# A change to a kernel

A Trainium2 kernel in raw Bass. Each change is traced through the code before it is run; then its result is given, and at the end why.

## The inputs

From the reference program:

~~~python
D_MODEL = 1024
BATCH = 1
SEQ = 512
DEPTH = 2
N_MIXERS = 2
N_DIFF_LAYERS = (DEPTH + 1) // 2
N_SWA_LAYERS = DEPTH // 2
DIFF_HEADS = 8
DIFF_HEAD_DIM = D_MODEL // DIFF_HEADS // 2
DIFF_Q_BLOCK = 128
SWA_Q_HEADS = 16
SWA_KV_HEADS = 4
SWA_GROUP = SWA_Q_HEADS // SWA_KV_HEADS
SWA_HEAD_DIM = D_MODEL // SWA_Q_HEADS
WINDOW = 128
SWA_BLOCK = WINDOW
ROPE_DIM = 64
ROPE_THETA = 10000.0
D_FF = 2816
CONV_WIDTH = 3
PLE_DIM = 256
EPS = 1e-6
DEPTH_2 = 1
CONV_CH = D_MODEL // 2
CONV_WIDTH_2 = 31
N_HEADS = 8
HEAD_DIM = 64
ATTN_WIDTH = N_HEADS * HEAD_DIM
D_FF_2 = ((8 * D_MODEL // 3 + 255) // 256) * 256
Q_BLOCK = 128
COL_SIZES = (2 * CONV_CH,
             ATTN_WIDTH,
             ATTN_WIDTH,
             ATTN_WIDTH,
             N_HEADS,
             D_MODEL,
             D_MODEL)
IN_COLS = sum(COL_SIZES)
COL_SPLITS = tuple(int(s) for s in np.cumsum(COL_SIZES)[:-1])
_drawn_inputs = setup_inputs
def setup_inputs(seed=0):
    out = dict(first_inputs(seed))
    for name, value in second_inputs(seed + 1).items():
        if name != "x":
            out[name + "_2"] = value
    return out
def setup_inputs(seed=0):
    import zlib
    import numpy as np
    out = dict(_drawn_inputs(seed))
    spreads = {}
    factors = {'ple_norm': 5.292,
     'swa_sinks': 8.0,
     'ffn_conv_b': 3.106,
     'g_mix_2': 5.589,
     'b_dw_2': 4.161,
     'g_conv_ln_2': 22.287,
     'b_conv_ln_2': 23.206,
     'g_q_2': 8.0,
     'g_k_2': 8.0,
     'g_ffn_2': 10.949}
    for name, (base, spread) in spreads.items():
        noise = np.random.default_rng([zlib.crc32(name.encode()), seed]).standard_normal(out[name].shape)
        drawn = base * np.exp(spread * noise) if base else spread * noise
        out[name] = __import__('jax').numpy.asarray(drawn.astype(out[name].dtype))
    for name, factor in factors.items():
        out[name] = (out[name] * factor).astype(out[name].dtype)
    return out
~~~

## The kernel

This version passes the check below. Parts that the changes do not touch are left out, as marked.

~~~python
from contextlib import ExitStack
import numpy as np
import concourse.bass as bass
from concourse import mybir
ALU = mybir.AluOpType
ACT = mybir.ActivationFunctionType
F32 = mybir.dt.float32
F32R = mybir.dt.float32r
I32 = mybir.dt.int32
AX = mybir.AxisListType.X
P = 128
T = 512
# ... lines 13 to 20 left out
BANKS = 7
EPS = 1e-6
# ... lines 23 to 27 left out
QSCALE = 64.0 ** -0.5
NEG = -1e30
STAGES = [("qk1a", 2, 2), ("v1", 8, 8), ("qk1", 14, 14), ("o1", 8, 8)]
# ... lines 31 to 40 left out
STAGE_BANKS = {"qk1a": (4, 5), "v1": (0, 1, 2, 3, 6, 2, 3, 0), "qk1": (1, 0),
# ... lines 42 to 46 left out
for _name, _ns, _nt in STAGES:
# ... lines 48 to 50 left out
    _banks = STAGE_BANKS.get(_name, (0, 1, 2, 3))
# ... lines 52 to 57 left out
JOIN_SLAB, JOIN_TILE = {}, {}
# ... lines 59 to 68 left out
    PCOLS[_name] = (_c, _c + _n)
    _c += _n
NPAR = _c
# ... lines 72 to 78 stand in the diff
def constants():
    c = np.zeros((P, NCON), np.float32)
    i = np.arange(P)
    def put(name, a):
        c[:, CCOLS[name][0]:CCOLS[name][1]] = a
    put("ident", np.eye(P))
    put("before", np.where(i[None, :] >= i[:, None], 0, NEG))
# ... lines 86 to 92 stand in the diff
        minus[r, h] = minus[32 + r, h] = -1
    put("minus", minus)
    inv = np.float32(10000.0) ** (-np.arange(0, 64, 2, dtype=np.float32) / np.float32(64))
    put("freq", inv.astype(np.float32)[i % 32][:, None])
    put("sign", np.where(i % 64 < 32, -1, 1)[:, None])
    return c
class Own:
    def __init__(self, eng, sem):
        self.eng, self.sem, self.n = eng, sem, 0
    def step(self, ins):
        ins.then_inc(self.sem, 1)
        self.n = self.n + 1
    def wait(self):
        self.eng.wait_ge(self.sem, self.n)
# ... lines 107 to 120 left out
def tile_of(stage, i, j):
    banks = STAGE_BANKS.get(stage, (0, 1, 2, 3))
    bank = banks[j % len(banks)]
    earlier = sum(banks[t % len(banks)] == bank for t in range(j))
    return bank, BEFORE[stage][bank] + earlier + i
def build(nc, xT, pT, posd, wts, par, con, lamd, outT):
    ctx = ExitStack()
    with ctx:
        def sb(name, shape, dt=F32):
            return ctx.enter_context(nc.sbuf_tensor(name, shape, dt))
        def sem(name):
            return ctx.enter_context(nc.semaphore(name))
# ... lines 133 to 142 left out
        R = sb("R", [P, T])
        acc = sb("acc", [P, T])
        sq = sb("sq", [P, 2, T])
# ... lines 146 to 149 left out
        con_sb = sb("con_sb", [P, NCON])
# ... lines 151 to 156 left out
        nmax = sb("nmax", [P, 8])
# ... lines 158 to 160 left out
        sum1 = sb("sum1", [P, 32])
        epsq = sb("epsq", [P, 32])
# ... lines 163 to 169 left out
        eps = sb("eps", [P, 1])
        gfm = sb("gfm", [P, KC])
        credit = sb("credit", [P, BANKS + 2])
        PS = ctx.enter_context(nc.psum_tensor("PS", [P, 8, T], F32))
# ... lines 174 to 185 left out
        def ccon(name, a=0, b=None):
            o, e = CCOLS[name]
            return con_sb[:, o + a:(e if b is None else o + b)]
# ... lines 189 to 193 left out
        ident = f32(identR)
        one = ccon("ones")
        ones = one.broadcast_to((P, P))
# ... lines 197 to 213 left out
        tile_free = [sem(f"tile_free{n}") for n in range(BANKS)]
# ... lines 215 to 226 left out
        score_done, max_ready, exp_ready, prob_ready = (
            sem("score_done"), sem("max_ready"), sem("exp_ready"), sem("prob_ready"))
        trans_done, pthi_ready, pt_ready, pv_done, o_ready = (
# ... lines 230 to 236 stand in the diff
            sem("mid_ready"), sem("conv_done"), sem("silu_ready"), sem("act_ready"),
            sem("ahi_ready"), sem("act_split"))
        phi_ready, p_split = sem("phi_ready"), sem("p_split")
# ... lines 240 to 266 left out
        PAIRS = {1: 8, 2: 8, 3: 4}
# ... lines 268 to 291 left out
                              3: (2 * p + r // 2, r % 2, 2)}[kind]
            return (t, part, parts) if t < NPROJ[kind] and part >= 0 else None
        PROJ = {1: "qk1", 2: "kq2", 3: "qk3"}
# ... lines 295 to 309 stand in the diff
            p = piece(kind, g)
            return p[0] if p and p[1] == p[2] - 1 else None
        def probs(kind):
            return prob3 if kind == 3 else prob
        def place_of(kind, t):
            if kind == 1:
                return t + 2, (t // 2 + 1) % 2, t % 2
            if kind == 2:
                return QT0[2] + 2 + t, t % 2 if t else 1, 0 if t else 1
            return QT0[3] + t, (t // 2) % 2, t % 2
# ... lines 320 to 336 left out
        def _(sp):
            def load(s, slot, freed):
                if freed is not None:
# ... lines 340 to 346 left out
            for m in range(KC):
                bank, before = tile_of("down2.2", m // 4, m % 4)
                sp.wait_ge(tile_free[bank], before + 2)
# ... lines 350 to 361 left out
        def _(pe):
            def mm(out, w, x, start, stop):
                return pe.matmul(out, w, x, start=start, stop=stop)
# ... lines 365 to 370 left out
            def open_tile(stage, i, j):
                bank, before = tile_of(stage, i, j)
                pe.wait_ge(tile_free[bank], before + 1)
# ... lines 374 to 456 left out
            def project_qk(stage, norm, t, part=0, parts=1):
                hi, lo, _ = split_of(norm)
                s, slot, _ = slab_of(stage, 0, t)
                out = PS[:, tile_of(stage, 0, t)[0], :]
# ... lines 461 to 468 left out
            def first_pair(stage, norm, meanwhile=None):
                hi, lo, ready = split_of(norm)
                for k in range(KC):
# ... lines 472 to 474 left out
                    for t in range(2):
# ... lines 476 to 480 left out
                        last = mm3(PS[:, tile_of(stage, 0, t)[0], :], whi[:, slot, c],
                                   wlo[:, slot, c], hi[:, k, :], lo[:, k, :], k == 0, k == KC - 1)
                        if k == KC - 1:
                            last.then_inc(slab_done, 1 + (t == 1 and meanwhile is not None))
            def all_values(kind):
                stage = f"v{kind}"
                for t in range(4, 8) if kind == 1 else range(4):
                    bank, before = tile_of(stage, 0, t)
                    pe.wait_ge(tile_free[bank], before + 2)
            def scores(kind, g):
# ... lines 491 to 496 left out
                if g == {2: 1, 3: 0}.get(kind):
# ... lines 498 to 501 left out
                    if kind == 3 and j == 0:
                        pe.wait_ge(cc_ready, 1)
# ... lines 504 to 511 stand in the diff
                        pe.wait_ge(tile_free[bank], before + 2)
                    rows, cols = slice(64 * s, 64 * s + 64), slice(qb * P, qb * P + P)
                    keys = slice(first * P, (first + nb) * P)
                    out = PS[:, score_bank(kind, n), 0:nb * P]
                    last = mm3(out, qkhi[rows, b, 0, cols], qklo[rows, b, 0, cols],
                               qkhi[rows, kb, 1, keys], qklo[rows, kb, 1, keys], True, kind == 1)
# ... lines 518 to 522 left out
                for s, out in enumerate(outs):
                    rows = slice(64 * s, 64 * s + 64)
                    if kind == 3:
                        h = 2 * j + s
                        mm(out, minusR[rows, h:h + 1].broadcast_to((64, P)), cc[rows, keys], False, False)
                for u in range(2):
                    for s, out in enumerate(outs):
                        rows = slice(64 * s, 64 * s + 64)
# ... lines 531 to 534 left out
                        last = mm(blocks, con[rows, 0, :], con[rows, c:c + len(masks), :], False, u == 1)
                        if u == 1:
                            last.then_inc(score_done, 1)
            def transposes(kind, g):
# ... lines 539 to 541 left out
                for s in range(HP[kind]):
# ... lines 543 to 547 left out
                    for k in range(nb):
                        last = pe.transpose(PS[:, 2 + n % 2, k * P:k * P + P],
                                            source[:, k * P:k * P + P], ident)
                    last.then_inc(trans_done, 1)
            def outputs(kind, g):
# ... lines 553 to 571 left out
                for n, (k, a, b, s) in enumerate(work):
                    head = {1: j, 2: 2 * (j // 4) + s, 3: 2 * j + s}[kind]
                    r, c = row_of(kind, g, s, k), (a - q0) * P
                    xs = [keys_of(buf, kind, g)[:, r, c:c + (b - a) * P] for buf in (pthi, ptlo)]
# ... lines 576 to 600 stand in the diff
                    scores(kind, 0)
                for t, part, parts in begin:
                    project_qk(PROJ[kind], norm, t, part, parts)
                    if kind == 3 and part == 0:
                        head_sums(2)
                if kind == 2:
                    scores(kind, 1)
                if kind == 3:
# ... lines 609 to 616 stand in the diff
                        t, part, parts = piece(kind, g)
# ... lines 618 to 629 stand in the diff
            def head_sums(t):
                bank, _ = tile_of(*qk3(t))
                pe.wait_ge(hsq_ready, t + 1)
                for b in range(TB):
                    last = mm(PS[:, bank, 2 * b:2 * b + 2], sq[:, t % 2, b * P:b * P + P], ccon("heads"),
                              True, True)
                last.then_inc(hsum_done, 1)
            def head_spread(t):
                bank, _ = tile_of(*qk3(t))
                pe.wait_ge(hinv_ready, t + 1)
                for b in range(TB):
                    for s in range(2):
                        one_head = hinv[:, t % 2, 2 * b + s:2 * b + s + 1].broadcast_to((P, 64))
                        last = mm(PS[64 * s:64 * s + 64, bank, b * P:b * P + P], one_head, ident, True, True)
# ... lines 644 to 671 left out
            norm_sum("attn0")
            values("v1", "attn0", 4, T, (1,), halfway=lambda: spread_norm("attn0"))
            values("v1", "attn0", 4, T, (2, 3))
# ... lines 675 to 681 stand in the diff
            embedding(0)
            first_pair("kq2a", "attn1", lambda: values("v2", "attn1", 2, 256, (0,), tell=False))
            norm_sum("attn1")
# ... lines 685 to 698 left out
            pe.wait_ge(tile_free[6], 3)
# ... lines 700 to 719 left out
            def mean():
                for c in range(CT):
                    pe.wait_ge(taps_done, c + 1)
                    last = mm(PS[:, 5, :], ones, cvo[:, c, :], c == 0, c == CT - 1)
# ... lines 724 to 765 left out
        def _(act):
# ... lines 767 to 776 left out
            def freed(stage, i, j):
                bank, before = tile_of(stage, i, j)
                act.wait_ge(tile_free[bank], before + 2)
            def square_and_high(norm, m, slot):
                n = NORMS.index(norm)
                c = KC * n + m
                if norm in GAIN:
                    name, col = GAIN[norm]
                    act.activation(chunks(Bhi[BUF[norm]])[:, m, :], X[:, m, :], ACT.Copy,
                                   scale=gain(name, col, m)).then_inc(xhi_ready, 1)
                if not (n == 0 and m < 2):
                    act.wait_ge(sq_used, c - 1)
                act.activation(sq[:, slot, :], X[:, m, :], ACT.Square).then_inc(sq_ready, 1)
# ... lines 790 to 844 left out
            def q_high(n, b, which):
                act.wait_ge(rope_ready, n + 1)
                act.activation(qkhi[:, b, which, :], qraw[:, n % 2, :], ACT.Copy,
                               scale=(QSCALE, 1.0)[which]).then_inc(qhi_ready, 1)
            def exps(kind, g):
                for s in range(2):
# ... lines 851 to 856 left out
                    total = sum1[:, g:g + 1] if kind == 1 and s == 0 else rsum[:, n % 4:n % 4 + 1]
                    act.activation(probs(kind)[:, 2 * (g % 2) + s, 0:nb * P],
                                   PS[:, score_bank(kind, n), 0:nb * P], ACT.Exp,
                                   bias=nmax[:, n % 4:n % 4 + 1], accum_out=total)\
                       .then_inc(exp_ready, 1)
# ... lines 862 to 880 left out
            def output_square(h):
                act.wait_ge(o_ready, h + 1)
                if h >= 2:
# ... lines 884 to 894 stand in the diff
                   .then_inc(ohi_ready, 1)
            def attention(kind):
                steps = 4 * PAIRS[kind]
# ... lines 898 to 902 left out
                for g in range(steps):
                    begun, halfway = finished(kind, g - 1), finished(kind, g - 2)
                    if g + 1 < steps:
                        exps(kind, g + 1)
                    if kind == 3 and begun is not None:
                        head_square(begun)
                    if kind == 3 and halfway is not None:
                        head_high(halfway)
                    prob_high(kind, g)
                    if kind < 3 and begun is not None:
                        q_high(*place_of(kind, begun))
                    if kind == 2:
                        for c in OSPLIT.get(g, ()):
                            output_high(OA, c)
                    if g % 4 == 0 and g:
                        evacuate(kind, g // 4 - 1)
# ... lines 919 to 925 stand in the diff
                    if kind == 3 and begun is not None:
                        head_root(begun)
                    done = finished(kind, g)
                    if done is not None and kind < 3:
                        swap_halves(PROJ[kind], done, place_of(kind, done)[0])
                    if done is not None and kind == 3:
                        used(*qk3(done))
                evacuate(kind, PAIRS[kind] - 1)
            def output_high(src, c):
                hi = pthi[:, c, :] if src is OA3 else chunks(Bhi[0])[:, c, :]
                act.wait_ge(o_ready, (OP0[3] if src is OA3 else OP0[2]) + c + 1)
                act.activation(hi, src[:, c, :], ACT.Copy).then_inc(ohi_ready, 1)
            def feed_forward(l, last=False):
                root(f"ffn{l}")
                n0 = l * FC
                for p, n in enumerate(PARTS):
                    stage = f"up{l}.{p}"
                    def body(i):
                        for pair in range(2):
                            q = PART0[p] + 2 * i + pair
                            for u in range(2):
                                used(stage, i, 2 * pair + u)
                                if l < 2:
                                    freed(stage, i, 2 * pair + u)
                                    act.activation(cv[:, 2 * pair + u, :], us[:, 2 * pair + u, :],
                                                   ACT.Identity, scale=conv_w[:, l, 1, u, bass.ds(q, 1)],
# ... lines 952 to 969 left out
            def embedding(l, nxt):
                for q in range(2):
                    used(f"pp{l}", 0, q)
                    for m in range(4):
                        bank, _ = tile_of(f"pp{l}", 0, 4 * q + m)
                        act.activation(pp[:, 4 * q + m, :], PS[:, bank, :], ACT.Copy)\
                           .then_inc(tile_free[bank], 1)
# ... lines 977 to 997 left out
            act.dma_start(con_sb[:, :], con).then_inc(con_in, 16)
# ... lines 999 to 1016 left out
            values("v1", (1,), 4, T)
            swap_halves("qk1", 0, 2)
# ... lines 1019 to 1024 stand in the diff
            residual("o1", "ffn0")
            fetch_p(0)
# ... lines 1027 to 1040 left out
            q_high(*place_of(2, 0))
# ... lines 1042 to 1049 left out
            for m in range(KC):
                act.wait_ge(sq_used, KC * NORMS.index("mix") + m - 1)
                act.activation(sq[:, m % 2, :], X[:, m, :], ACT.Square, scale=cpar("final_norm", m))\
# ... lines 1053 to 1056 left out
            act.activation(mixc[:, :], mixc[:, :], ACT.Sqrt).then_inc(root_ready, 2)
# ... lines 1058 to 1067 left out
            own.wait()
            own.step(act.activation(frow[:, 1, :], frow[:, 1, :], ACT.Exp, scale=-1.0))
            own.wait()
            act.activation(frow[:, 1, :], frow[:, 1, :], ACT.Ln, bias=1.0).then_inc(f_exp, 1)
            def head_square(t):
# ... lines 1073 to 1075 left out
                act.activation(sq[:, t % 2, :], qraw3[:, t % 2, :], ACT.Square).then_inc(hsq_ready, 1)
            def head_root(t):
# ... lines 1078 to 1081 left out
                act.activation(hinv[:, t % 2, :], PS[:, bank, 0:2 * TB], ACT.Sqrt, scale=1.0 / 64,
                               bias=eps[:, 0:1]).then_inc(hroot_ready, 1)
            def head_high(t):
                _, b, u = place_of(3, t)
                bank, before = tile_of(*qk3(t))
                act.wait_ge(tile_free[bank], before + 2)
# ... lines 1088 to 1126 left out
            for c in range(CT):
# ... lines 1128 to 1130 left out
                act.activation(sq[:, c % 2, :], cvo[:, c, :], ACT.Square).then_inc(csq_ready, 1)
# ... lines 1132 to 1140 left out
            for c in range(CT):
                act.wait_ge(cn_ready, c + 1)
                own.step(act.activation(cvo[:, c, :], cvo[:, c, :], ACT.Silu,
                                        scale=cpar("g_ln", c), bias=cpar("b_ln", c)))
            own.wait()
# ... lines 1146 to 1160 left out
        def _(dve):
            own = Own(dve, dve_step)
            tt, stt, ts = dve.tensor_tensor, dve.scalar_tensor_tensor, dve.tensor_scalar
            def done(stage, i, j):
                dve.wait_ge(slab_done, slab_of(stage, i, j)[0] + 1)
            def scaled(out, stage, i, j):
                bank, _ = tile_of(stage, i, j)
                tt(out, PS[:, bank, :], R[:, :], ALU.mult).then_inc(tile_free[bank], 1)
# ... lines 1169 to 1176 left out
            def add_square(norm, m, slot):
                c = KC * NORMS.index(norm) + m
                dve.wait_ge(sq_ready, c + 1)
                tt(acc[:, :], acc[:, :], sq[:, slot, :], ALU.add).then_inc(sq_used, 1)
# ... lines 1181 to 1184 left out
            def clear_sum():
                own.step(dve.memset(acc[:, :], 0.0))
                own.wait()
            def factor(norm):
                n = NORMS.index(norm)
                dve.wait_ge(root_ready, n + 1)
                dve.reciprocal(rcol[:, :], rootc[:, :]).then_inc(rcol_ready, 1)
                dve.wait_ge(rspread, n + 1)
                dve.tensor_copy(R[:, :], PS[:, 7, :]).then_inc(r_ready, 1)
# ... lines 1194 to 1200 left out
            def residual(stage, norm):
                if norm:
                    clear_sum()
                def body(i):
                    for j in range(4):
                        m = 4 * i + j
                        done(stage, i, j)
                        bank, before = tile_of(stage, i, j)
                        tt(X[:, m, :], X[:, m, :], PS[:, bank, :], ALU.add)\
                            .then_inc(tile_free[bank], 1)
# ... lines 1211 to 1213 left out
            def values_low(stage, halves, width):
                n0 = {"v1": 0, "v2": 2 * TB, "v3": 3 * TB}[stage]
                for hf in halves:
                    for t in range(TB):
# ... lines 1218 to 1232 left out
                        ins.then_inc(tile_free[bank], 1)
# ... lines 1234 to 1239 left out
            def rope(stage, t, n):
                bank, before = tile_of(stage, 0, t)
                b = n % 2
                dve.wait_ge(swap_ready, n + 1)
                if n >= 2:
                    dve.wait_ge(q_ready, n - 1)
                    dve.wait_ge(qhi_ready, n - 1)
                tt(qraw[:, b, :], PS[:, bank, :], rC, ALU.mult).then_inc(tile_free[bank], 1)
                own.step(tt(swap[:, b, :], swap[:, b, :], rS, ALU.mult))
                own.wait()
                dve.wait_ge(tile_free[bank], before + 2)
                tt(qraw[:, b, :], qraw[:, b, :], swap[:, b, :], ALU.add).then_inc(rope_ready, 1)
# ... lines 1252 to 1255 left out
            def maxima(kind, g):
                nb = band(kind, g % 4)[1]
                for s in range(2):
                    n = SC0[kind] + 2 * g + s
                    dve.wait_ge(score_done, n + 1)
                    src, c = PS[:, score_bank(kind, n), 0:nb * P], n % 4
                    if kind == 2:
                        own.step(dve.tensor_reduce(nmax[:, 4 + c:5 + c], src, AX, ALU.max,
                                                   negate=True))
                    else:
                        dve.tensor_reduce(nmax[:, c:c + 1], src, AX, ALU.max, negate=True)\
                            .then_inc(max_ready, 1)
                if kind == 2:
                    own.wait()
                    c = (SC0[2] + 2 * g) % 4
                    h = head_of(g // 4, 0)
                    minus_sinks = nsink[:, h:h + 5:4]
                    tt(nmax[:, c:c + 2], nmax[:, 4 + c:6 + c], minus_sinks, ALU.min)\
                        .then_inc(max_ready, 2)
                    dve.wait_ge(max_ready, SC0[2] + 2 * g + 2)
                    tt(sdiff[:, c:c + 2], nmax[:, c:c + 2], minus_sinks, ALU.subtract)\
                        .then_inc(sdiff_ready, 1)
            def normalise(kind, g):
# ... lines 1279 to 1281 left out
                dve.wait_ge(exp_ready, n + 2)
                if kind == 2:
                    dve.wait_ge(sink_ready, g + 1)
                    own.step(tt(rsum[:, c:c + 2], rsum[:, c:c + 2], rsum[:, 4 + c:6 + c], ALU.add))
                    own.wait()
                if kind == 1:
                    own.step(dve.reciprocal(rinv[:, c + 1:c + 2], rsum[:, c + 1:c + 2]))
                    own.wait()
                    own.step(stt(rinv[:, c:c + 1], sum1[:, g:g + 1], lam[:, 5:6], rinv[:, c + 1:c + 2],
                                 ALU.mult, ALU.mult))
                    own.wait()
                    stt(pr[:, b + 1, :], pr[:, b + 1, :], rinv[:, c:c + 1], pr[:, b, :],
                        ALU.mult, ALU.add).then_inc(prob_ready, 1)
                else:
                    own.step(dve.reciprocal(rinv[:, c:c + 2], rsum[:, c:c + 2]))
                    own.wait()
# ... lines 1298 to 1308 left out
            def norm_output(h):
                dve.wait_ge(obc_done, h + 1)
                tt(OA[:, h, :], OA[:, h, :], PS[:, spread_bank(h), :], ALU.mult).then_inc(onorm_ready, 1)
            def normed_low(h):
                dve.wait_ge(ohi_ready, h + 1)
                stt(chunks(Blo[0])[:, h, :], OA[:, h, :], gs[:, 0:1], f32(chunks(Bhi[0])[:, h, :]),
# ... lines 1315 to 1324 stand in the diff
                dve.wait_ge(ohi_ready, OP0[3 if src is OA3 else 2] + c + 1)
                tt(lo, src[:, c, :], f32(hi), ALU.subtract).then_inc(o_split, 1)
            def attention(kind):
                steps = 4 * PAIRS[kind]
                if kind == 2:
                    maxima(kind, 1)
                if kind == 3:
                    maxima(kind, 0)
                    head_norm(2)
                if kind > 1:
                    normalise(kind, 0)
                for g in range(steps):
# ... lines 1337 to 1347 stand in the diff
                    if kind == 3 and begun is not None:
                        head_scaled(begun)
                    if kind == 3 and halfway is not None:
                        if g:
                            head_norm(halfway)
                        head_low(halfway)
# ... lines 1354 to 1368 stand in the diff
            def feed_forward(l):
                factor(f"ffn{l}")
                n0 = l * FC
                for p, n in enumerate(PARTS):
                    stage = f"up{l}.{p}"
                    def body(i):
                        for pair in range(2):
# ... lines 1376 to 1379 left out
                            if l < 2:
                                for u in range(2):
                                    c, x = cv[:, 2 * pair + u, :], us[:, 2 * pair + u, :]
                                    dve.wait_ge(mid_ready, 2 * (n0 + q) + u + 1)
                                    own.step(stt(c[:, 1:T], x[:, 0:T - 1], conv_w[:, l, 0, u, bass.ds(q, 1)],
                                                 c[:, 1:T], ALU.mult, ALU.add))
                                    own.wait()
                                    stt(c[:, 0:T - 1], x[:, 1:T], conv_w[:, l, 2, u, bass.ds(q, 1)],
                                        c[:, 0:T - 1], ALU.mult, ALU.add).then_inc(conv_done, 1)
# ... lines 1389 to 1392 left out
                            else:
                                g, v = cv[:, 2 * pair, :], us[:, 2 * pair + 1, :]
                                bank, before = tile_of(stage, i, 2 * pair + 1)
                                dve.wait_ge(tile_free[bank], before + 2)
                            own.wait()
# ... lines 1398 to 1412 left out
            def embedding(l, nxt):
                factor(f"ple{l}")
                clear_sum()
                for m in range(KC + 2):
# ... lines 1417 to 1419 left out
                    if 1 <= m <= KC:
# ... lines 1421 to 1423 left out
                        own.wait()
                        tt(X[:, c, :], X[:, c, :], PS[:, 7, :], ALU.add).then_inc(ple_added, 1)
                    if m >= 2:
                        dve.wait_ge(ple_added, KC * l + m - 1)
                        low_and_add(nxt, m - 2, m % 2)
# ... lines 1429 to 1435 stand in the diff
            own.step(tt(gfm[:, :], cpar("final_norm", 0, KC), cpar("g_mix", 0, KC), ALU.mult))
            own.step(ts(nsink[:, :], cpar("sinks", 0, 16), -1.0, None, ALU.mult))
# ... lines 1438 to 1442 left out
            dve.tensor_copy(constR[:, :, :], con_sb[:, 0:3 * P].rearrange("p (n c) -> p n c", n=3))\
               .then_inc(consts_ready, 1)
            for r in (0, 64):
                dve.tensor_copy(constS[r:r + 64, :, :], con_sb[64 - r:128 - r, 0:3 * P]
                                .rearrange("p (n c) -> p n c", n=3)).then_inc(swapped_ready, 1)
            dve.tensor_copy(minusR[:, :], con_sb[:, CCOLS["minus"][0]:CCOLS["minus"][1]])\
# ... lines 1449 to 1454 left out
            own.wait()
            own.step(ts(A[:, 1, :], A[:, 1, :], ccon("freq"), None, ALU.mult))
            own.wait()
            own.step(ts(A[:, 3, :], A[:, 1, :], 1.0 / (2 * np.pi), MAGIC, ALU.mult, ALU.add))
            own.wait()
            own.step(ts(A[:, 3, :], A[:, 3, :], MAGIC, None, ALU.subtract))
            own.wait()
            c1 = 6.28125
            c2 = float(np.float32(int((2 * np.pi - c1) * 2 ** 20) / 2 ** 20))
            c3 = 2 * np.pi - c1 - c2
            for c in (c1, c2, c3):
                own.step(stt(A[:, 1, :], A[:, 3, :], -c, A[:, 1, :], ALU.mult, ALU.add))
                own.wait()
            own.step(ts(A[:, 1, :], A[:, 1, :], float(np.float32(3.1415925)),
                        float(np.float32(-3.1415925)), ALU.min, ALU.max))
            own.wait()
            own.step(ts(A[:, 2, :], A[:, 1, :], -1.0, None, ALU.mult))
            own.wait()
            own.step(tt(A[:, 2, :], A[:, 1, :], A[:, 2, :], ALU.max))
            own.wait()
            own.step(ts(A[:, 2, :], A[:, 2, :], -1.0, np.pi / 2, ALU.mult, ALU.add))
# ... lines 1476 to 1479 left out
            own.wait()
            dve.tensor_reduce(lam[:, 0:2], M, AX, ALU.add).then_inc(consts_ready, 1)
# ... lines 1482 to 1484 left out
            own.wait()
            own.step(ts(lam[:, 5:6], lam[:, 4:5], -LAM_INIT, None, ALU.add))
# ... lines 1487 to 1489 left out
            own.step(ts(sinT[:, :], sinT[:, :], ccon("sign"), None, ALU.mult))
            own.wait()
            def rope_tables():
                own.step(tt(rC, cosT[:, :], R[:, :], ALU.mult))
                own.step(tt(rS, sinT[:, :], R[:, :], ALU.mult))
                own.wait()
            rope_tables()
            for t in range(2):
                rope("qk1a", t, t)
# ... lines 1499 to 1501 left out
            maxima(1, 0)
            normalise(1, 0)
            values_low("v1", (1,), T)
            rope("qk1", 0, 2)
# ... lines 1506 to 1511 stand in the diff
            for h in (6, 7):
                normed_low(h)
# ... lines 1514 to 1519 left out
            for t in range(2):
                rope("kq2a", t, QT0[2] + t)
# ... lines 1522 to 1524 left out
            maxima(2, 0)
            rope("kq2", 0, QT0[2] + 2)
# ... lines 1527 to 1534 left out
            own.step(dve.memset(R[:, :], 0.0))
            own.wait()
            for m in range(KC):
                c = KC * NORMS.index("mix") + m
                dve.wait_ge(sq_ready, c + 1)
                tt(R[:, :], R[:, :], sq[:, m % 2, :], ALU.add).then_inc(sq_used, 1)
                dve.wait_ge(sq_used, c + 1)
            def mix_factors():
                dve.wait_ge(ss_done, NORMS.index("mix") + 1)
                own.step(ts(mixc[:, 0:TB], PS[:, 7, TB:2 * TB], 1.0 / D, None, ALU.mult))
                own.step(ts(mixc[:, TB:2 * TB], PS[:, 7, 0:TB], 1.0 / D, EPS, ALU.mult, ALU.add))
                own.wait()
                stt(mixc[:, 0:TB], mixc[:, TB:2 * TB], EPS, mixc[:, 0:TB], ALU.mult, ALU.add)\
                    .then_inc(mixc_ready, 1)
                dve.wait_ge(root_ready, NORMS.index("mix") + 1)
                dve.reciprocal(mixc[:, :], mixc[:, :]).then_inc(rcol_ready, 2)
                dve.wait_ge(rspread, NORMS.index("mix"))
                dve.tensor_copy(R[:, :], PS[:, 7, :]).then_inc(r_ready, 1)
# ... lines 1553 to 1574 left out
            def gate_a(q):
                b = 3 * (q % 2)
                dve.wait_ge(asig_ready, q + 1)
                bank, before = tile_of("a3", 0, 2 * q)
                dve.wait_ge(tile_free[bank], before + 2)
# ... lines 1580 to 1591 left out
            def head_scaled(t):
# ... lines 1593 to 1596 left out
                tt(qraw3[:, t % 2, :], PS[:, bank, :], R[:, :], ALU.mult).then_inc(rope_ready, 1)
            dve.wait_ge(f_done, 1)
            own.step(tt(frow[:, 0, :], PS[0:8, 6, :], R[0:8, :], ALU.mult))
            own.wait()
            own.step(ts(frow[:, 0, :], frow[:, 0, :], cpar("b_forget")[0:8], None, ALU.add))
            own.wait()
# ... lines 1603 to 1610 left out
            own.wait()
            own.step(dve.memset(frow[:, 1, :], 1.0))
            own.wait()
# ... lines 1614 to 1616 left out
            def head_inverse(t):
                dve.wait_ge(hroot_ready, t + 1)
                dve.reciprocal(hinv[:, t % 2, :], hinv[:, t % 2, :]).then_inc(hinv_ready, 1)
            def head_norm(t):
# ... lines 1621 to 1623 left out
                tt(qraw3[:, t % 2, :], qraw3[:, t % 2, :], PS[:, bank, :], ALU.mult)\
                    .then_inc(tile_free[bank], 1)
# ... lines 1626 to 1658 left out
            def gate_attention(q):
                done("ao3", 0, q)
                for m in (2 * q, 2 * q + 1):
                    bank, _ = tile_of("ao3", 0, m)
                    tt(G[:, m, :], G[:, m, :], PS[:, bank, :], ALU.mult).then_inc(tile_free[bank], 1)
# ... lines 1664 to 1671 left out
            def join_conv(q):
                done("gc3", 0, JOIN_SLAB["conv", q])
                for u in range(2):
                    m = 2 * q + u
                    dve.wait_ge(sig_ready, 3 * KC + m + 1)
                    bank, before = tile_of("gc3", 0, JOIN_TILE["conv", q] + u)
                    t = t6[:, m % 6, :]
                    tt(t, t, PS[:, bank, :], ALU.mult).then_inc(tile_free[bank], 1)
                    dve.wait_ge(tile_free[bank], before + 2)
                    tt(G[:, m, :], G[:, m, :], t, ALU.add).then_inc(a_ready, 1)
# ... lines 1682 to 1697 left out
            own.wait()
# ... lines 1699 to 1707 left out
            own.wait()
# ... lines 1709 to 1715 left out
def slabs_of(inputs):
    out = np.empty((SLABS, P, D), np.float32)
    at = [0]
    def put(a):
        out[at[0]] = a.reshape(P, -1)
        at[0] += 1
    def tiles(w, cols, nk=KC, rows=None):
# ... lines 1723 to 1795 left out
def small_parameters(inputs):
    out = np.empty((P, NPAR), np.float32)
    def put(name, a):
        lo, hi = PCOLS[name]
        out[:, lo:hi] = a.reshape(P, hi - lo)
# ... lines 1801 to 1844 left out
~~~

## The check

Each version is built for the chip and then run in the instruction-level simulator with its race detector on. The run must end, and the outputs must be finite and agree with the reference within bounds. A version can fail by a data race, a semaphore race, a deadlock, NaN or inf, wrong values, a read of memory that it has not written, or a refusal by the build. The simulator fills memory that was never written with NaN and refuses most reads of bytes that still belong to an earlier tile.

## Change 1, to the kernel above

~~~diff
--- before.py
+++ after.py
@@ -72,7 +72,7 @@
 CCOLS = {}
 _c = 0
 for _name, _n in (("ident", P), ("before", P), ("after", P), ("ones", 1), ("heads", 2),
-                  ("pick", 16), ("minus", 8), ("freq", 1), ("sign", 1)):
+                  ("minus", 8), ("freq", 1), ("sign", 1)):
     CCOLS[_name] = (_c, _c + _n)
     _c += _n
 NCON = _c
@@ -86,7 +86,6 @@
     put("after", np.where(i[None, :] <= i[:, None], 0, NEG))
     put("ones", 1)
     put("heads", i[:, None] // 64 == np.arange(2)[None, :])
-    put("pick", np.arange(16)[None, :] == 7)
     minus = np.zeros((P, 8))
     for h in range(8):
         r = 64 * (h % 2) + h
@@ -230,7 +229,7 @@
             sem("trans_done"), sem("pthi_ready"), sem("pt_ready"), sem("pv_done"), sem("o_ready"))
         osq_ready, osum_done, oroot_ready, orinv_ready = (
             sem("osq_ready"), sem("osum_done"), sem("oroot_ready"), sem("orinv_ready"))
-        epsq_ready = sem("epsq_ready")
+        ovar_ready = sem("ovar_ready")
         obc_done, onorm_ready, ohi_ready, o_split = (
             sem("obc_done"), sem("onorm_ready"), sem("ohi_ready"), sem("o_split"))
         mid_ready, conv_done, silu_ready, act_ready, ahi_ready, act_split = (
@@ -295,15 +294,23 @@
         AHEAD = {1: 1, 2: 2, 3: 1}
         HP = {1: 1, 2: 2, 3: 2}
         OFIRST = 6
-        SPREAD = {28: (0, 1), 29: (2, 3), 30: (4, 5)}
+        TAIL = 26
+        SPREAD = {27: (0, 1), 28: (2, 3), 29: (4, 5)}
         OSPLIT = {29: (0, 1, 2), 30: (3, 4), 31: (5, 6)}
         BEGUN = {1: {}, 2: {-2: 0, -1: 1}, 3: {-2: 2, -1: 3}}
         NPROJ = {1: 14, 2: 8, 3: 8}
         def score_bank(kind, n):
-            return (4, 5)[n % 2] if kind == 1 else \
+            if kind == 1:
+                g, s = n // 2, n % 2
+                return (1 - s) if g >= TAIL and g % 2 == 0 else 4 + s
+            return \
                 (4, 5, 6, 1)[n % 4] if kind == 2 else (4, 5, 6)[(n - SC0[3]) % 3]
         def spread_bank(h):
-            return h % 2 + (0 if h < OFIRST else 4)
+            return 6 if h < OFIRST else 4 + h % 2
+        def scored(kind, g):
+            if kind == 1 and g > TAIL:
+                return [x for x in ((g + 1, g + 2) if g == TAIL + 1 else (g + 2,)) if x < 32]
+            return [g + AHEAD[kind]] if g + AHEAD[kind] < 4 * PAIRS[kind] else []
         def finished(kind, g):
             if g < 0:
                 return BEGUN[kind].get(g)
@@ -504,8 +511,11 @@
                 outs = []
                 for s in range(2):
                     n = SC0[kind] + 2 * g + s
-                    back = {1: 2, 2: 4, 3: 3}[kind]
-                    if n >= back:
+                    back = {1: 4 if g > TAIL else 2, 2: 4, 3: 3}[kind]
+                    if kind == 1 and g == TAIL:
+                        bank, before = tile_of("qk1", 0, 12 + s)
+                        pe.wait_ge(tile_free[bank], before + 2)
+                    elif n >= back:
                         pe.wait_ge(exp_ready, n - back + 1)
                     if kind == 2 and g == 1 and s == 1:
                         bank, before = tile_of("kq2", 0, 0)
@@ -576,25 +586,25 @@
                     last = mm3(PS[:, 7, a * P:b * P], vhi[:, k, head, :], vlo[:, k, head, :],
                                xs[0], xs[1], n == 0, n == len(work) - 1)
                 last.then_inc(pv_done, 1)
-            def output_squares(h):
-                if h == OFIRST:
-                    pe.wait_ge(oroot_ready, 1)
+            def output_sums(h):
+                if h >= OFIRST:
+                    pe.wait_ge(onorm_ready, OFIRST)
                 pe.wait_ge(osq_ready, h + 1)
-                last = mm(PS[0:8, 6, :], ccon("pick", 7 - h, 15 - h), sq[:, h % 2, :],
-                          h in (0, OFIRST), False)
-                if h in (OFIRST - 1, 7):
-                    pe.wait_ge(epsq_ready, 1 if h < OFIRST else 2)
-                    rows = epsq[:, :].rearrange("p (h q) -> p h q", q=4)
-                    for q in range(4):
-                        last = mm(PS[0:8, 6, q * P:q * P + P], rows[:, :, q], ident, False, q == 3)
+                for q in range(4):
+                    c = 4 * h + q
+                    last = mm(PS[:, 6, c:c + 1], sq[:, h % 2, q * P:q * P + P], one, True, True)
                 last.then_inc(osum_done, 1)
             def spread_factor(h):
                 pe.wait_ge(orinv_ready, 1 if h < OFIRST else 2)
-                if h >= 2:
-                    pe.wait_ge(onorm_ready, h - 1)
-                row = CCOLS["ident"][0] + h
-                mm(PS[:, spread_bank(h), :], con_sb[0:8, row:row + 1].broadcast_to((8, P)),
-                   (R if h < OFIRST else acc)[0:8, :], True, True).then_inc(obc_done, 1)
+                if 0 < h < OFIRST:
+                    pe.wait_ge(onorm_ready, h)
+                if h >= OFIRST:
+                    pe.wait_ge(exp_ready, 64)
+                for q in range(4):
+                    c = 4 * h + q
+                    last = mm(PS[:, spread_bank(h), q * P:q * P + P],
+                              epsq[:, c:c + 1].broadcast_to((P, P)), ident, True, True)
+                last.then_inc(obc_done, 1)
             def attention(kind, norm, begin):
                 steps = 4 * PAIRS[kind]
                 if kind == 2:
@@ -609,8 +619,8 @@
                     scores(kind, 0)
                     head_spread(2)
                 for g in range(steps):
-                    if g + AHEAD[kind] < steps:
-                        scores(kind, g + AHEAD[kind])
+                    for x in scored(kind, g):
+                        scores(kind, x)
                     if kind == 3 and g and finished(kind, g - 2) is not None:
                         head_spread(finished(kind, g - 2))
                     if piece(kind, g):
@@ -618,12 +628,16 @@
                         project_qk(PROJ[kind], norm, t - 2 if kind == 3 else t, part, parts)
                     if kind == 1:
                         if g % 4 == 1 and g > 4:
-                            output_squares(g // 4 - 1)
-                        for h in SPREAD.get(g, ()):
+                            if g // 4 - 1 < OFIRST:
+                                output_sums(g // 4 - 1)
+                        for h in SPREAD.get(g, ())[:1]:
                             spread_factor(h)
                     transposes(kind, g)
                     if g and g % GROUP == 0:
                         outputs(kind, g - 1)
+                    if kind == 1:
+                        for h in SPREAD.get(g, ())[1:]:
+                            spread_factor(h)
                     if kind == 3 and finished(kind, g - 1) is not None:
                         head_sums(finished(kind, g - 1))
                 outputs(kind, steps - 1)
@@ -675,7 +689,9 @@
             scores(1, 0)
             values("v1", "attn0", 4, T, range(4), half=1)
             attention(1, "attn0", ((0, 0, 1), (1, 0, 2)))
-            output_squares(7)
+            for h in range(OFIRST, 8):
+                output_sums(h)
+            pe.wait_ge(exp_ready, 64)
             tiles("o1", KC, chunks(Bhi[0]), chunks(Blo[0]), KC, (o_split, 0), lead=3,
                   late=8 - OFIRST, meanwhile=lambda: [spread_factor(h) for h in range(OFIRST, 8)])
             feed_forward(0)
@@ -884,11 +900,9 @@
                     act.wait_ge(osum_done, h - 1)
                 act.activation(sq[:, h % 2, :], OA[:, h, :], ACT.Square).then_inc(osq_ready, 1)
             def output_root(last):
-                act.wait_ge(osum_done, 8 if last else OFIRST)
-                if last:
-                    act.wait_ge(orinv_ready, 1)
-                act.activation(acc[0:8, :], PS[0:8, 6, :], ACT.Sqrt, scale=1.0 / P)\
-                   .then_inc(oroot_ready, 1)
+                act.wait_ge(ovar_ready, 2 if last else 1)
+                cols = epsq[:, 4 * OFIRST:32] if last else epsq[:, 0:4 * OFIRST]
+                act.activation(cols, cols, ACT.Sqrt).then_inc(oroot_ready, 1)
             def normed_high(h):
                 act.wait_ge(onorm_ready, h + 1)
                 act.activation(chunks(Bhi[0])[:, h, :], OA[:, h, :], ACT.Copy, scale=gs[:, 0:1])\
@@ -919,7 +933,7 @@
                         if kind == 1:
                             output_square(g // 4 - 1)
                     if kind == 1:
-                        for h in SPREAD.get(g, ()):
+                        for h in SPREAD.get(g - 1, ())[1:] + SPREAD.get(g, ())[:1]:
                             normed_high(h)
                         if g == 4 * OFIRST + 1:
                             output_root(False)
@@ -1019,6 +1033,7 @@
             q_high(*place_of(1, 0))
             attention(1)
             output_square(7)
+            act.activation(nmax[:, 4:5], eps[:, 0:1], ACT.Sqrt)
             output_root(True)
             for h in (6, 7):
                 normed_high(h)
@@ -1315,10 +1330,15 @@
                     ALU.mult, ALU.subtract).then_inc(o_split, 1)
             def invert_output_root(last):
                 dve.wait_ge(oroot_ready, 2 if last else 1)
-                dve.reciprocal((acc if last else R)[0:8, :], acc[0:8, :]).then_inc(orinv_ready, 1)
+                cols = epsq[:, 4 * OFIRST:32] if last else epsq[:, 0:4 * OFIRST]
+                dve.reciprocal(cols, cols).then_inc(orinv_ready, 1)
             def square_sums(a, b):
-                stt(epsq[:, a:b], sum1[:, a:b], P * EPS, sum1[:, a:b], ALU.mult, ALU.mult)\
-                    .then_inc(epsq_ready, 1)
+                own.step(stt(epsq[:, a:b], sum1[:, a:b], EPS, sum1[:, a:b], ALU.mult, ALU.mult))
+            def output_variance(a, b):
+                dve.wait_ge(osum_done, b // 4)
+                own.wait()
+                stt(epsq[:, a:b], PS[:, 6, a:b], 1.0 / P, epsq[:, a:b], ALU.mult, ALU.add)\
+                    .then_inc(ovar_ready, 1)
             def output_low(src, c):
                 hi, lo = ((pthi[:, c, :], ptlo[:, c, :]) if src is OA3 else
                           (chunks(Bhi[0])[:, c, :], chunks(Blo[0])[:, c, :]))
@@ -1337,11 +1357,13 @@
                     begun, halfway = finished(kind, g - 1), finished(kind, g - 2)
                     if kind == 3 and g and halfway is not None:
                         head_inverse(halfway)
-                    if g + AHEAD[kind] < steps:
-                        maxima(kind, g + AHEAD[kind])
+                    if kind == 1 and g == TAIL - 1:
+                        rope("qk1", begun, place_of(1, begun)[0])
+                    for x in scored(kind, g):
+                        maxima(kind, x)
                     if kind == 3:
                         taps(TAPS_A_STEP[g % 4])
-                    if kind < 3 and begun is not None:
+                    if kind < 3 and begun is not None and (kind, g) != (1, TAIL - 1):
                         rope(PROJ[kind], begun, place_of(kind, begun)[0])
                     if kind < 3 and halfway is not None:
                         q_low(*place_of(kind, halfway))
@@ -1354,15 +1376,20 @@
                     if kind == 1:
                         if g == 4 * OFIRST:
                             square_sums(0, g)
+                        if g == 4 * OFIRST + 1:
+                            output_variance(0, 4 * OFIRST)
                         if g == 4 * OFIRST + 2:
                             invert_output_root(False)
-                        for h in SPREAD.get(g, ()):
+                        for h in SPREAD.get(g, ())[:1]:
                             norm_output(h)
-                        for h in SPREAD.get(g - 1, ()):
+                        for h in SPREAD.get(g - 2, ())[1:] + SPREAD.get(g - 1, ())[:1]:
                             normed_low(h)
                     if g + 1 < steps:
                         normalise(kind, g + 1)
                     prob_low(kind, g)
+                    if kind == 1:
+                        for h in SPREAD.get(g, ())[1:]:
+                            norm_output(h)
                     if kind == 2:
                         for c in OSPLIT.get(g, ()):
                             output_low(OA, c)
@@ -1429,7 +1456,6 @@
             for b in range(BANKS):
                 dve.memset(credit[:, b:b + 1], 0.0).then_inc(tile_free[b], 1)
             own.step(dve.memset(f32(cc[:, :]), 0.0))
-            own.step(dve.memset(epsq[:, :], 1.0))
             dve.memset(eps[:, :], EPS).then_inc(consts_ready, 1)
             clear_sum()
             dve.wait_ge(par_in, 16)
@@ -1506,6 +1532,7 @@
             q_low(*place_of(1, 0))
             attention(1)
             square_sums(4 * OFIRST, 32)
+            output_variance(4 * OFIRST, 32)
             invert_output_root(True)
             for h in (6, 7):
                 norm_output(h)
~~~

### Trace

1. The diff, in order.
- Constants: "pick" leaves `CCOLS` and `constants()`.
- Semaphores: `epsq_ready` becomes `ovar_ready`.
- Tables: `TAIL = 26`; `SPREAD` moves to 27, 28, 29; kind-1 `score_bank` uses banks 1, 0 for even g >= 26; `spread_bank` is 6 for h < 6; `scored` is new.
- PE `scores`: the back distance changes, and `tile_free` is awaited at g = 26.
- PE: `output_sums` writes bank 6 columns, `spread_factor` reads `epsq` columns, the loop order changes, and `exp_ready` 64 is awaited before "o1".
- ACT: `output_root` works on `epsq`, the `normed_high` order shifts, and a dummy Sqrt into `nmax[:, 4:5]` is added.
- DVE: `square_sums`, `output_variance`, an in-place reciprocal, an earlier rope at g = 25, two-ahead maxima; the `epsq` memset goes.

2. Constants. `con_sb[:, 0:3 * P]`, `ccon` and `minusR` use offsets from `CCOLS` or the unchanged front columns. Both uses of "pick" that the diff shows disappear together. This closes for the printed lines.

3. Score schedule for kind 1, 32 steps. `scored` gives g+1 up to g = 26 (25 gives 26, 26 gives 27), then 27 gives 28 and 29, 28 gives 30, 29 gives 31, and 30 and 31 give nothing. Each of 1..31 occurs once, in order, on PE and DVE alike. Counts on `score_done` and `max_ready` therefore keep their meaning.

4. Do bank waits match? g = 26 uses bank 1 (s=0) and bank 0 (s=1). `STAGE_BANKS` gives qk1 (1, 0), so tile 12 is bank 1 and tile 13 bank 0, and `before + 2` means that rope has freed each. Rope waits `swap_ready`, so ACT's read is over too.
- g = 27, n = 54: exp >= 51, which is n = 50, the last user of bank 4.
- g = 28, n = 56: exp >= 53, which is n = 52, bank 1.
- g = 29, n = 58: exp >= 55, n = 54, bank 4.
- g = 31, n = 62: exp >= 59, n = 58, bank 4.
Exps follow `max_ready`, so DVE's read is covered as well.

5. `nmax` has four slots by n % 4. For n = 56..63 the back distance of 4 protects them. Does n = 52, with no exp wait, overwrite slot 0 while exp 48 reads it? DVE ran `normalise(1, 25)` at g = 24, which waits `exp_ready` n + 2 = 52. Closed by that wait.

6. Rope at g = 25. The `piece` line for kind 1 is left out. `begin` is `((0, 0, 1), (1, 0, 2))`, so tile 1 ends inside the loop. Scores(4) at g = 3 need tile 1's `q_low`, which follows two steps after it finishes, and maxima(4) precede `q_low` in step 3; so tile 1 ends at g = 0. With four steps per pair, tile 13 ends at g = 24, so `begun` at 25 is 13 and not None.
Could it deadlock? Rope(13) waits ACT's `swap_halves` at the end of ACT step 24, which needs PE step 24 and earlier DVE work. PE step 25 then passes `tile_free` and issues scores(26), after which DVE takes maxima(26). The second rope is skipped by `(kind, g) != (1, TAIL - 1)`. `q_high` at ACT 25 and `q_low` at DVE 26 precede scores(28) at PE 27. No cycle.

7. Sums. `output_sums(h)` runs at g = 5, 9, ..., 25 for h = 0..5; g = 29 is guarded out; 6 and 7 run after attention. With `sq` as stationary and `one` as moving, the output is [128, 1], the sum over the head's features for each query, at column 4h+q. Each matmul is a whole group, so clearing the bank's bits loses nothing; the Trainium skill's PSUM page says first_mm clears bits and not data. `osum_done` gains one per head, so `b // 4` gives 6 and 8. The `sq` slot wait of `output_square`, `h - 1`, still names the head two back.

8. The value: `epsq = EPS * sum1^2`, then `PS / P + epsq`, then Sqrt, reciprocal. The old form was `(sum + P*EPS*sum1^2) / P`, equal. `sum1[:, g]` with g = 4h+q matches the column order. `square_sums` writes all of 0:24 and later 24:32 before any read, so the removed memset leaves nothing unwritten; `own.wait()` stands between it and the in-place `stt`.

9. Order on `epsq` at g = 25 and 26: DVE variance waits `osum_done` 6; PE's sums(5) at step 25 need only `osq_ready` 6 from ACT step 24 and scores(26). ACT's root waits `ovar_ready` 1, DVE's reciprocal at 26 waits `oroot_ready` 1, and PE's spread at 27 waits `orinv_ready` 1. A straight chain.

10. Bank 6 sharing. Spread(0) overwrites sums 0..5, but `orinv_ready` follows the variance read. Spread(h) for h = 1..5 waits `onorm_ready` h, the read of the preceding head. Sums 6 and 7 wait `onorm_ready` 6. PE and DVE never meet there. The broadcast column against `ident` yields `epsq[n, c]` on every row, the form `head_spread` also uses.

11. Steps 27 to 29 for deadlock. PE 27: scores 28, 29; spread(0); transposes(27); spread(1) waits norm_output(0). DVE 27: maxima 28, 29, norm_output(0), normalise(28), prob_low(27), norm_output(1). Scores(29) need exps(27), done in ACT step 26. PE 28: scores 30, spread(2) after norm_output(1), transposes, outputs(27), spread(3) after norm_output(2), which DVE 28 does before normalise. Step 29 repeats this with 4 and 5.
`normed_high` runs 0 at 27; 1, 2 at 28; 3, 4 at 29; 5 at 30. `normed_low` runs 0 at 28; 1, 2 at 29; 3, 4 at 30; 5 at 31. Both ascend, and each low follows its high.

12. After attention. Do o1 tiles overwrite scores in banks 0 and 1, which carry no tile credit? `pe.wait_ge(exp_ready, 64)` covers n = 60, 61. Spread(6), (7) use banks 4 and 5, last read by exps(31), also below 64. Sums(7) need output_square(7), after outputs(31); then variance, root, reciprocal, spread in sequence. PE issues both sums before "o1", so nothing waits backward.

13. The dummy `act.activation(nmax[:, 4:5], eps[:, 0:1], ACT.Sqrt)` carries no increment. Kind 1 uses `nmax` columns 0 to 3 only. Column 4 is next written by DVE in kind-2 maxima, and read only after that. Is that overwrite ordered? The next ACT instruction, `output_root(True)`, increments `oroot_ready`, on which DVE waits. The Trainium skill's TensorE page calls the ACT queue strict FIFO but claims completion in program order only for matmuls. So the link rests on later ACT completions covering the dummy. Hundreds of ACT instructions and many waits stand between; a race here would be a matter of detector strictness, not of a real overlap. It stays a residual risk.

14. Weighing. No wait is short, no cycle appears, and the arithmetic is equal. The riskiest new access to real data is scores in banks 0 and 1, closed by the `before + 2` wait at g = 26 and by `exp_ready` 64 before "o1". The uncredited dummy write to `nmax` is the main doubt, with a data race as the alternative. The forecast is a pass.

Verdict before the run: it passes the check (chance of passing: 78 in 100).

### Result

The version passed the check. It also gave the right result on a Trainium2 chip.

## Why change 1 passed

A near version deadlocked:

~~~text
DeadlockException: Deadlock detected!
simulate(): machine quiescent with 30 timeline(s) still parked — deadlock:
  core 0 I-10442: parked on SemWait { wait: SyncWait { sync_type: semaphore, id: 140, ant_name: Some("max_ready"), wait_mode: sem_ge_imm, wait_value: Some(54), wait_reg: None }, receive_overhead_ns: 4 }
  core 0 I-128: parked on SemWait { wait: SyncWait { sync_type: semaphore, id: 102, ant_name: Some("hi_ready"), wait_mode: sem_ge_reg, wait_value: None, wait_reg: Some("Pool_tmp_125") }, receive_overhead_ns: 35 }
[cut]
~~~

From that version to this one:

~~~diff
--- before.py
+++ after.py
@@ -309,6 +309,6 @@
             return 6 if h < OFIRST else 4 + h % 2
         def scored(kind, g):
-            if kind == 1 and g >= TAIL:
-                return [x for x in ((g + 1, g + 2) if g == TAIL else (g + 2,)) if x < 32]
+            if kind == 1 and g > TAIL:
+                return [x for x in ((g + 1, g + 2) if g == TAIL + 1 else (g + 2,)) if x < 32]
             return [g + AHEAD[kind]] if g + AHEAD[kind] < 4 * PAIRS[kind] else []
         def finished(kind, g):
@@ -1358,9 +1358,11 @@
                     if kind == 3 and g and halfway is not None:
                         head_inverse(halfway)
+                    if kind == 1 and g == TAIL - 1:
+                        rope("qk1", begun, place_of(1, begun)[0])
                     for x in scored(kind, g):
                         maxima(kind, x)
                     if kind == 3:
                         taps(TAPS_A_STEP[g % 4])
-                    if kind < 3 and begun is not None:
+                    if kind < 3 and begun is not None and (kind, g) != (1, TAIL - 1):
                         rope(PROJ[kind], begun, place_of(kind, begun)[0])
                     if kind < 3 and halfway is not None:
~~~

The place where it could most easily break is the entry of the tail at g = 26, where scores move into banks 1 and 0. There PE runs `pe.wait_ge(tile_free[bank], before + 2)` for tiles 12 and 13, and only `rope` of those tiles gives that credit. DVE runs the rope of tile 13 in step 25, the step in which it also takes `maxima(1, 26)`. The line that keeps it right is `if kind == 1 and g == TAIL - 1:` with its `rope`, ahead of the maxima.

The near version lacks it. DVE waits in `maxima(1, 26)` for `score_done` 54, PE waits for bank 0, and the rope that frees bank 0 stands behind DVE's wait. Tile 12 is already free, so s = 0 gives `max_ready` 53; I-10442, parked at `max_ready` 54, is then likely the wait before exps(26), s = 1.

Hunk 1 likely breaks a second cycle (not run): with `g >= TAIL`, `maxima(1, 28)` falls in DVE step 26, ahead of the `q_low` of tile 13 that scores(28) need. The deciding rule comes from the code: one queue must not wait for what its own later instruction releases. The message fits it.

The trace in hindsight. Step 6 decided it: it found the rope of tile 13 ahead of maxima(26), and `q_low` at DVE step 26 ahead of scores(28) at PE step 27. Its tile schedule rested on the left-out `piece` lines, inferred from `begin`; the near version's stop at 54 agrees. Step 2's "Both uses" is false: the diff drops three lines with "pick" (the table entry, the `put`, the matmul operand). In step 13 the doubt over the dummy Sqrt into `nmax[:, 4:5]` is settled for the simulator's detector; the chip run shows only a right result.

To carry over. When scores move into PSUM banks that projection tiles still hold, check that the engine that frees the last such tile does so before its own queue waits for those scores.
